# Rebalancing engine work in the RG-LRU splits and folding the residual base of the last expert's MoE sum into PSUM accumulation

A Trainium2 kernel in Tile, reviewed for correctness before it was run.

## The reference

~~~python
import math
import jax, jax.numpy as jnp
from jax import lax
import numpy as np
D_MODEL = 1024
BATCH = 1
SEQ = 512
DEPTH = 2
N_EVEN = (DEPTH + 1) // 2
N_ODD = DEPTH // 2
D_A = D_MODEL // 2
D_B = D_MODEL // 2
CONV_A = 31
CONV_B = 3
D_IN_EVEN = 2 * D_A + 3 * D_B
D_RNN = D_MODEL
RNN_BLOCK = 256
RNN_HEADS = D_RNN // RNN_BLOCK
CONV_C = 4
LRU_C = 8.0
N_EXPERTS = 16
N_EXPERT_GROUPS = 4
EXPERTS_PER_GROUP = N_EXPERTS // N_EXPERT_GROUPS
TOP_K = 2
D_EXPERT = D_MODEL
MOE_BLOCK = 128
LN_EPS = 1e-5
ALPHA = (2.0 * DEPTH) ** 0.25
BETA = (8.0 * DEPTH) ** -0.25
kernel_name = "hybrid_conformer_shortconv_rglru_grouped_moe_deepnorm"
def layer_norm(x, g, b):
    xf = x.astype(jnp.float32)
    mu = jnp.mean(xf, axis=-1, keepdims=True)
    var = jnp.mean(jnp.square(xf - mu), axis=-1, keepdims=True)
    y = (xf - mu) * lax.rsqrt(var + LN_EPS)
    return (y * g.astype(jnp.float32) + b.astype(jnp.float32)).astype(x.dtype)
def causal_depthwise_conv(x, w):
    k, c = w.shape
    return lax.conv_general_dilated(
        x, w[:, None, :].astype(x.dtype), window_strides=(1,), padding=[(k - 1, 0)],
        dimension_numbers=("NWC", "WIO", "NWC"), feature_group_count=c)
def conv_mixer(x, w_in, a_dw, a_dw_b, a_ln_g, a_ln_b, b_dw, w_out):
    u = jnp.einsum("bsd,de->bse", x, w_in)
    a_val, a_gate, b_b, b_c, b_x = jnp.split(
        u, [D_A, 2 * D_A, 2 * D_A + D_B, 2 * D_A + 2 * D_B], axis=-1)
    a = a_val * jax.nn.sigmoid(a_gate)
    a = causal_depthwise_conv(a, a_dw) + a_dw_b
    a = jax.nn.silu(layer_norm(a, a_ln_g, a_ln_b))
    bb = b_b * causal_depthwise_conv(b_c * b_x, b_dw)
    return jnp.einsum("bse,ed->bsd", jnp.concatenate([a, bb], axis=-1), w_out)
def _linear_recurrence_combine(c1, c2):
    a1, b1 = c1
    a2, b2 = c2
    return a1 * a2, a2 * b1 + b2
def rglru_mixer(x, w_in, c_dw, c_dw_b, w_gate_a, b_gate_a, w_gate_x, b_gate_x, lam, w_out):
    bsz, seq, _ = x.shape
    u = jnp.einsum("bsd,de->bse", x, w_in)
    y_branch, xr = jnp.split(u, 2, axis=-1)
    xr = causal_depthwise_conv(xr, c_dw) + c_dw_b
    xh = xr.reshape(bsz, seq, RNN_HEADS, RNN_BLOCK)
    r = jax.nn.sigmoid(jnp.einsum("bshi,hij->bshj", xh, w_gate_a) + b_gate_a)
    i = jax.nn.sigmoid(jnp.einsum("bshi,hij->bshj", xh, w_gate_x) + b_gate_x)
    r = r.reshape(bsz, seq, D_RNN).astype(jnp.float32)
    i = i.reshape(bsz, seq, D_RNN)
    log_a = -LRU_C * r * jax.nn.softplus(-lam.astype(jnp.float32))
    a = jnp.exp(log_a)
    mult = jnp.sqrt(-jnp.expm1(2.0 * log_a))
    b = mult * (i * xr).astype(jnp.float32)
    _, h = lax.associative_scan(_linear_recurrence_combine, (a, b), axis=1)
    out = jax.nn.gelu(y_branch) * h.astype(x.dtype)
    return jnp.einsum("bse,ed->bsd", out, w_out)
def route(xf, w_router, b_router):
    t = xf.shape[0]
    logits = (xf @ w_router + b_router).astype(jnp.float32)
    probs = jax.nn.softmax(logits, axis=-1)
    pg = probs.reshape(t, N_EXPERT_GROUPS, EXPERTS_PER_GROUP)
    group_score = lax.top_k(pg, TOP_K)[0].sum(-1)
    g_sel = jnp.argmax(group_score, axis=-1)
    p_in = jnp.take_along_axis(pg, g_sel[:, None, None], axis=1)[:, 0]
    top_p, top_i = lax.top_k(p_in, TOP_K)
    expert_idx = g_sel[:, None] * EXPERTS_PER_GROUP + top_i
    gates = top_p / jnp.sum(top_p, axis=-1, keepdims=True)
    return expert_idx, gates
def moe(x, w_router, b_router, w1, w3, w2):
    bsz, seq, d = x.shape
    t = bsz * seq
    xf = x.reshape(t, d)
    e_idx, gates = route(xf, w_router, b_router)
    n_assign = t * TOP_K
    e_flat = e_idx.reshape(n_assign)
    tok_flat = jnp.repeat(jnp.arange(t, dtype=jnp.int32), TOP_K)
    g_flat = gates.reshape(n_assign)
    order = jnp.argsort(e_flat)
    e_s, tok_s, g_s = e_flat[order], tok_flat[order], g_flat[order]
    counts = jnp.bincount(e_flat, length=N_EXPERTS)
    padded = (counts + MOE_BLOCK - 1) // MOE_BLOCK * MOE_BLOCK
    start = jnp.cumsum(counts) - counts
    pend = jnp.cumsum(padded)
    pstart = pend - padded
    dest = pstart[e_s] + jnp.arange(n_assign, dtype=jnp.int32) - start[e_s]
    n_blocks = -(-n_assign // MOE_BLOCK) + N_EXPERTS
    n_pad = n_blocks * MOE_BLOCK
    x_pad = jnp.zeros((n_pad, d), x.dtype).at[dest].set(xf[tok_s])
    block_expert = jnp.minimum(
        jnp.searchsorted(pend, jnp.arange(n_blocks, dtype=pend.dtype) * MOE_BLOCK, side="right"),
        N_EXPERTS - 1)
    def expert_block(args):
        xb, e = args
        hb = jax.nn.silu(xb @ w1[e]) * (xb @ w3[e])
        return hb @ w2[e]
    y_pad = lax.map(expert_block, (x_pad.reshape(n_blocks, MOE_BLOCK, d), block_expert))
    y = y_pad.reshape(n_pad, d)[dest] * g_s[:, None].astype(x.dtype)
    out = jnp.zeros((t, d), x.dtype).at[tok_s].add(y)
    return out.reshape(bsz, seq, d)
def setup_inputs(seed: int = 0) -> dict:
    key = jax.random.key(seed)
    ks = jax.random.split(key, 26)
    nrm = lambda k, shape, s: jax.random.normal(k, shape, jnp.float32) * s
    a0 = jax.random.uniform(ks[19], (N_ODD, D_RNN), jnp.float32, 0.9, 0.999)
    s0 = a0 ** (1.0 / LRU_C)
    lam = jnp.log(s0) - jnp.log1p(-s0)
    return {
        "x": nrm(ks[0], (BATCH, SEQ, D_MODEL), 1.0),
        "ln1_g": 1.0 + nrm(ks[1], (DEPTH, D_MODEL), 0.02),
        "ln1_b": nrm(ks[2], (DEPTH, D_MODEL), 0.02),
        "ln2_g": 1.0 + nrm(ks[3], (DEPTH, D_MODEL), 0.02),
        "ln2_b": nrm(ks[4], (DEPTH, D_MODEL), 0.02),
        "even_w_in": nrm(ks[5], (N_EVEN, D_MODEL, D_IN_EVEN), D_MODEL ** -0.5),
        "even_a_dw": nrm(ks[6], (N_EVEN, CONV_A, D_A), CONV_A ** -0.5),
        "even_a_dw_b": nrm(ks[7], (N_EVEN, D_A), 0.02),
        "even_a_ln_g": 1.0 + nrm(ks[8], (N_EVEN, D_A), 0.02),
        "even_a_ln_b": nrm(ks[9], (N_EVEN, D_A), 0.02),
        "even_b_dw": nrm(ks[10], (N_EVEN, CONV_B, D_B), CONV_B ** -0.5),
        "even_w_out": nrm(ks[11], (N_EVEN, D_A + D_B, D_MODEL), BETA * (D_A + D_B) ** -0.5),
        "odd_w_in": nrm(ks[12], (N_ODD, D_MODEL, 2 * D_RNN), D_MODEL ** -0.5),
        "odd_c_dw": nrm(ks[13], (N_ODD, CONV_C, D_RNN), CONV_C ** -0.5),
        "odd_c_dw_b": nrm(ks[14], (N_ODD, D_RNN), 0.02),
        "odd_w_gate_a": nrm(ks[15], (N_ODD, RNN_HEADS, RNN_BLOCK, RNN_BLOCK), RNN_BLOCK ** -0.5),
        "odd_b_gate_a": nrm(ks[16], (N_ODD, RNN_HEADS, RNN_BLOCK), 0.02),
        "odd_w_gate_x": nrm(ks[17], (N_ODD, RNN_HEADS, RNN_BLOCK, RNN_BLOCK), RNN_BLOCK ** -0.5),
        "odd_b_gate_x": nrm(ks[18], (N_ODD, RNN_HEADS, RNN_BLOCK), 0.02),
        "odd_lam": lam,
        "odd_w_out": nrm(ks[20], (N_ODD, D_RNN, D_MODEL), BETA * D_RNN ** -0.5),
        "w_router": nrm(ks[21], (D_MODEL, N_EXPERTS), D_MODEL ** -0.5),
        "b_router": nrm(ks[22], (N_EXPERTS,), 0.01),
        "moe_w1": nrm(ks[23], (DEPTH, N_EXPERTS, D_MODEL, D_EXPERT), D_MODEL ** -0.5),
        "moe_w3": nrm(ks[24], (DEPTH, N_EXPERTS, D_MODEL, D_EXPERT), D_MODEL ** -0.5),
        "moe_w2": nrm(ks[25], (DEPTH, N_EXPERTS, D_EXPERT, D_MODEL), BETA * D_EXPERT ** -0.5),
    }
def reference(x, ln1_g, ln1_b, ln2_g, ln2_b, even_w_in, even_a_dw, even_a_dw_b, even_a_ln_g,
              even_a_ln_b, even_b_dw, even_w_out, odd_w_in, odd_c_dw, odd_c_dw_b, odd_w_gate_a,
              odd_b_gate_a, odd_w_gate_x, odd_b_gate_x, odd_lam, odd_w_out, w_router, b_router,
              moe_w1, moe_w3, moe_w2):
    for layer in range(DEPTH):
        j = layer // 2
        if layer % 2 == 0:
            m = conv_mixer(x, even_w_in[j], even_a_dw[j], even_a_dw_b[j], even_a_ln_g[j],
                           even_a_ln_b[j], even_b_dw[j], even_w_out[j])
        else:
            m = rglru_mixer(x, odd_w_in[j], odd_c_dw[j], odd_c_dw_b[j], odd_w_gate_a[j],
                            odd_b_gate_a[j], odd_w_gate_x[j], odd_b_gate_x[j], odd_lam[j],
                            odd_w_out[j])
        x = layer_norm(ALPHA * x + m, ln1_g[layer], ln1_b[layer])
        f = moe(x, w_router, b_router, moe_w1[layer], moe_w3[layer], moe_w2[layer])
        x = layer_norm(ALPHA * x + f, ln2_g[layer], ln2_b[layer])
    return x
_drawn_inputs = setup_inputs
def setup_inputs(seed=0):
    import zlib
    import numpy as np
    out = dict(_drawn_inputs(seed))
    spreads = {}
    factors = {'even_a_ln_g': 3.03, 'even_a_ln_b': 4.335, 'odd_b_gate_a': 32.962, 'odd_b_gate_x': 8.0}
    for name, (base, spread) in spreads.items():
        noise = np.random.default_rng([zlib.crc32(name.encode()), seed]).standard_normal(out[name].shape)
        drawn = base * np.exp(spread * noise) if base else spread * noise
        out[name] = __import__('jax').numpy.asarray(drawn.astype(out[name].dtype))
    for name, factor in factors.items():
        out[name] = (out[name] * factor).astype(out[name].dtype)
    return out
~~~

## The kernel before

This version passed the check below.

Parts that the change does not touch are left out, as marked.

~~~python
import math
from collections import deque
from contextlib import ExitStack
import concourse.bass as bass
import concourse.tile as tile
from concourse import mybir
from concourse.bass import ds
from concourse.masks import make_identity
from concourse._compat import with_exitstack
F32 = mybir.dt.float32
F32R = mybir.dt.float32r
BF = mybir.dt.bfloat16
I32 = mybir.dt.int32
AF = mybir.ActivationFunctionType
OP = mybir.AluOpType
AX = mybir.AxisListType
P = 128
T = 512
NT = T // P
D = 1024
KD = D // P
HALF = 512
E = 16
NG = 4
EPG = E // NG
EPS = 1e-5
ALPHA = 4.0 ** 0.25
LRU_C = 8.0
NV = 21
NW = 12
FIXED = 2
SMALL = (2, 5, 8, 11, 13)
BIG = [q for q in range(FIXED, E) if q not in SMALL]
ROOM = [64 if q in SMALL else 96 if q in BIG[3:] else P for q in range(E)]
def pt(ap, p=P):
    return ap.rearrange("(k p) n -> p k n", p=p)
class Stream:
# ... lines 38 to 58 left out
    def plan_half(self, w, m, j, c):
# ... lines 60 to 62 left out
        self.plan(4, src if w.ranked else src(), True)
    def plan_experts(self, ws, halves=True):
        n = len(ws)
        for e, w in enumerate(ws):
# ... lines 67 to 79 left out
    def pump(self, cap=None):
        cap = self.cap if cap is None else cap
        while self.queue and self.used() + 1 + self.queue[0][2] <= cap:
# ... lines 83 to 88 left out
            raw = self.tile(big, n, F32, f"raw{self.loads % self.raws}" if self.raws < 99 else "raw")
# ... lines 90 to 93 left out
    def split(self):
# ... lines 95 to 101 left out
        wh, wl = self.tile(big, n, F32R, f"wh{i}"), self.tile(big, n, F32R, f"wl{i}")
# ... lines 103 to 134 left out
class Weights:
    def __init__(self, k, layer, place):
        self.k, self.layer, self.place, self.ranked, self.reg = k, layer, place, place >= FIXED, None
    def __call__(self, name):
# ... lines 139 to 150 left out
class Small:
# ... lines 152 to 162 left out
    def rows_in(self, xe):
        self.xs = self.turned(xe, "xs")
    def unit(self, ps, stat, w, first, last, after=None):
        for i in range(2):
            for h in range(2):
# ... lines 168 to 185 left out
    def turn(self, h):
        if h == 0:
            self.hts = self.turned(self.hm, "hts")
    def w2(self, j):
        if j == 0:
            self.ys = self.k.bank()
        self.unit(self.ys, self.hts[2 * j:2 * j + 2], self.ws.get(), j == 0, j == 3)
class Block:
# ... lines 194 to 203 left out
    def rows_in(self, xe):
# ... lines 205 to 211 left out
        if self.plain:
# ... lines 213 to 216 left out
            self.rest = lambda: [self.k.hilo(t[:, 0, 4 * h:4 * h + 4], t[:, 1, 4 * h:4 * h + 4], f[:, 4 * h:4 * h + 4])
                                 for h in range(2)]
    def unit(self, pss, stat, w, first, last, after=None):
        if len(w) == 1:
            for i in range(2):
# ... lines 222 to 251 left out
    def turn(self, h):
# ... lines 253 to 255 left out
        for i in range(4):
            self.hts[4 * h + i] = (m[0][:, i], m[1][:, i])
    def w2(self, j):
        if j == 0:
            self.ys = [self.k.bank(s=f"p1{h}") for h in range(2)]
# ... lines 261 to 266 left out
class Trunk:
    def __init__(self, ctx, tc, I, out, dbg=None):
        self.tc, self.nc, self.I, self.out = tc, tc.nc, I, out
        self.dbg = dbg or {}
        self.cp = ctx.enter_context(tc.tile_pool(name="consts", bufs=1))
        self.vp = ctx.enter_context(tc.tile_pool(name="vp", bufs=NV))
        self.rp = ctx.enter_context(tc.tile_pool(name="rows", bufs=1))
        self.wp = ctx.enter_context(tc.tile_pool(name="wp", bufs=NW))
        self.sp = ctx.enter_context(tc.tile_pool(name="small", bufs=3))
        self.pp = ctx.enter_context(tc.tile_pool(name="psum", bufs=8, space=bass.MemoryType.PSUM))
# ... lines 277 to 283 left out
    def take(self, pool, shape, dt, s, tag):
        if self.kept is None:
            return pool.tile(list(shape), dt, name=self.nm(s), tag=tag)
        key = (tag, s, tuple(shape))
        if key not in self.kept:
            self.kept[key] = pool.tile(list(shape), dt, name=self.nm(s), tag=tag)
# ... lines 290 to 304 left out
    def R(self, which, s="r"):
        return self.take(self.rp, [P, D], F32, s, which)
    def bank(self, shape=(P, HALF), s="b"):
        ps = self.take(self.pp, (P, HALF), F32, s, "b")
        n = math.prod(shape[1:])
# ... lines 310 to 314 left out
    def C(self, shape, dt=F32, s="c"):
        n = self.nm(s)
        return self.cp.tile(shape, dt, name=n, tag=n)
    def S(self, shape, dt=F32, s="s", bufs=3):
        return self.sp.tile(shape, dt, name=self.nm(s), tag=s, bufs=bufs)
    def hilo(self, hi, lo, src, act=True):
        if act:
            self.nc.scalar.activation(hi, src, AF.Copy)
# ... lines 323 to 422 left out
    def stats(self, parts):
# ... lines 424 to 426 left out
        return self.moments(st[:, 0:len(parts)])
    def moments(self, st):
        nc = self.nc
        mv = self.S([P, 5], F32, "mv", bufs=4)
# ... lines 431 to 433 left out
        return mv
    def halves(self, z, n=HALF):
        return [z[:, h * n:(h + 1) * n] for h in range(2)]
    def turn_half(self, xs):
# ... lines 438 to 477 left out
    def project_half(self, ps, xT, w, half):
        c = slice(half * 2 * P, (half + 1) * 2 * P)
        self.mm3(ps[:, c], [((w[0][:, k], w[1][:, k]), (xT[k][0][:, c], xT[k][1][:, c])) for k in range(KD)])
    def project_first(self, xT, get, halves):
        ws = []
        halves[0](lambda: ws.append(get()))
# ... lines 484 to 494 left out
    def out_weights(self, n):
        for _ in range(min(n, len(self.wo_left))):
            self.wo[self.wo_left.pop(0)] = self.ws.get()
    def out_part(self, t, ks, mix, first, last, hs=(0, 1)):
        nc = self.nc
        if first:
# ... lines 501 to 515 left out
    def out_all(self, seq, ks, mix, g, b, ops):
        ws = self.ws
        B, A = ks[:4], ks[4:]
# ... lines 519 to 559 left out
    def out_sum(self, t, h):
# ... lines 561 to 565 left out
        v.scalar_tensor_tensor(q, self.xrows[t][h], ALPHA, self.po[t][h], op0=OP.mult, op1=OP.add)
        v.bn_stats(st[:, h], q)
    def out_finish(self, t):
        for h in range(2):
            self.out_sum(t, h)
        self.out_done(t)
    def out_done(self, t):
        z, st = self.z[t]
        self.z[t] = z, self.moments(st)
        del self.xrows[t], self.po[t]
    def plan_even(self):
# ... lines 577 to 581 left out
        ks = self.korder(0)
        for idx, c in enumerate(self.order0):
            self.ws.plan_cols(self.I["even_w_in"][0], c)
            if 15 <= idx < 19:
                self.ws.plan_rows(self.I["even_w_out"][0], ks.pop(0))
        for k in ks:
            self.ws.plan_rows(self.I["even_w_out"][0], k)
    def korder(self, layer):
        return list(range(KD)) if layer else [4, 5, 6, 7, 0, 1, 2, 3]
    def conv_mixer(self, xT, first, prm, hook):
        nc, ws = self.nc, self.ws
        W_A, B_A, W_B = 0, 31, 34
# ... lines 594 to 596 left out
        def conv_v(i, av):
            acc = self.bank()
            nc.scalar.activation(acc, av, AF.Identity, bias=prm[:, i, B_A:B_A + 1],
                                 scale=prm[:, i, W_A + 30:W_A + 31])
            o = acc
            for s in list(range(2, 31)) + [1]:
# ... lines 603 to 608 left out
        def conv_g(i, av):
            acc = self.W([P, T], F32, "cacc")
            nc.scalar.activation(acc, av, AF.Identity, bias=prm[:, i, B_A:B_A + 1],
                                 scale=prm[:, i, W_A + 30:W_A + 31])
            self.conv[i] = acc
            for s in range(1, 31):
                tmp = self.W([P, T], F32, "ctmp")
                nc.scalar.activation(tmp[:, 0:T - s], av[:, 0:T - s], AF.Copy, scale=prm[:, i, 30 - s:31 - s])
                nc.gpsimd.tensor_tensor(acc[:, s:], acc[:, s:], tmp[:, 0:T - s], op=OP.add)
                yield
        def taps(n):
            while n > 0 and (active or todo):
                while todo and len(active) < 2:
                    active.append(todo.popleft())
                g = active.pop(0)
                try:
                    next(g)
# ... lines 626 to 630 left out
        pend = {}
        for idx, c in enumerate(self.order0):
            hook(idx)
            ps = first.pop(0) if first else self.project_in(xT, ws.get())
            if 15 <= idx < 19:
                self.out_weights(1)
            if c < 4:
                pend["val"] = ps
            elif c < 8:
                i = c - 4
                av = self.W([P, T], F32, "av")
                nc.scalar.activation(av, ps, AF.Sigmoid)
                nc.vector.tensor_tensor(av, av, pend.pop("val"), op=OP.mult)
                if i == 1:
                    side = conv_g(i, av)
                else:
                    todo.append(conv_v(i, av))
            elif c >= 16:
                i = c - 16
                cx = pend.pop("c")
                nc.vector.tensor_tensor(cx, cx, ps, op=OP.mult)
                y = self.W([P, T], F32, "by")
# ... lines 653 to 657 left out
            elif c >= 12:
                pend["c"] = self.W([P, T], F32, "cc")
                nc.scalar.activation(pend["c"], ps, AF.Copy)
            else:
                i = c - 8
                y = pend.pop("y")
                nc.vector.tensor_tensor(y, y, ps, op=OP.mult)
                m = self.V([P, 2, T], F32R, "mixb")
                self.hilo(m[:, 0], m[:, 1], y, False)
                self.mixb[4 + i] = m
            taps(6 if idx < 12 else 5)
# ... lines 669 to 675 left out
    def even_out(self, prm, g, b, meanwhile):
        nc = self.nc
        G_A, BE_A = 32, 33
        nt, am = {}, {}
        def norm(t):
            ps = self.bank()
            for i in range(4):
                nc.tensor.transpose(ps[:, i * P:(i + 1) * P], self.conv[i][:, t * P:(t + 1) * P], self.ident)
            mv = self.stats([ps])
            nt[t] = self.W([P, HALF], F32, "nt")
            nc.vector.tensor_scalar(nt[t], ps, mv[:, 0:1], mv[:, 3:4], op0=OP.subtract, op1=OP.mult)
        def back(t):
            ps = self.bank([P, 4, P])
            for i in range(4):
                nc.tensor.transpose(ps[:, i], nt[t][:, i * P:(i + 1) * P], self.ident)
            sl = self.W([P, 4, P], F32, "sl")
            for i in range(4):
                nc.scalar.activation(sl[:, i], ps[:, i], AF.Silu,
                                     bias=prm[:, i, BE_A:BE_A + 1], scale=prm[:, i, G_A:G_A + 1])
            am[t] = self.V([P, 2, 4, P], F32R, "mixa")
            self.hilo(am[t][:, 0], am[t][:, 1], sl)
        def mix(k, t):
            if k < 4:
# ... lines 699 to 702 left out
    def plan_odd(self):
# ... lines 704 to 707 left out
        for s in self.order1:
# ... lines 709 to 716 left out
            elif s[0] == "o":
                ws.plan_rows(I["odd_w_out"][0], ks.pop(0))
        for k in ks:
            ws.plan_rows(I["odd_w_out"][0], k)
# ... lines 721 to 725 left out
        nc.vector.memset(t[:, 2], math.e)
        nc.gpsimd.tensor_tensor(t[:, 3], t[:, 2], t[:, 1], op=OP.pow)
        nc.vector.tensor_scalar(t[:, 4], t[:, 3], 2.0, None, op0=OP.add)
        nc.vector.reciprocal(t[:, 4], t[:, 4])
        nc.vector.tensor_tensor(t[:, 4], t[:, 3], t[:, 4], op=OP.mult)
        nc.vector.tensor_tensor(t[:, 5], t[:, 4], t[:, 4], op=OP.mult)
        nc.vector.memset(t[:, 6], 1.0 / 19.0)
        for c in range(17, 0, -2):
            nc.vector.tensor_tensor(t[:, 6], t[:, 6], t[:, 5], op=OP.mult)
            nc.vector.tensor_scalar(t[:, 6], t[:, 6], 1.0 / c, None, op0=OP.add)
        nc.vector.tensor_tensor(t[:, 6], t[:, 6], t[:, 4], op=OP.mult)
        nc.vector.tensor_scalar(t[:, 7], t[:, 0], 0.0, LRU_C / 2, op0=OP.max, op1=OP.mult)
        nc.vector.scalar_tensor_tensor(t[:, 7], t[:, 6], LRU_C, t[:, 7], op0=OP.mult, op1=OP.add)
        self.lsc = self.C([P, n])
        nc.vector.tensor_copy(self.lsc, t[:, 7])
    def rglru_mixer(self, xT, first, wa, prm, hook):
        nc, ws, v, lsc = self.nc, self.ws, self.nc.vector, self.lsc
        W_C, B_C, B_GA, B_GX = 0, 4, 5, 6
        hs, self.mixo = {}, {}
        xc, xch = {}, {}
        wg = {0: [wa]}
        ys, work = {}, deque()
        def recurrence(h, tp, t1):
            hv = self.V([P, 2, T], F32, "hv")
            for i in range(2):
                v.tensor_scalar(tp[i], tp[i], 1.0, None, op0=OP.add)
                for c in self.halves(tp[i], T // 2):
                    v.reciprocal(c, c)
                    yield 1.8
                aa = self.W([P, T], F32, "aa")
                v.tensor_scalar(aa, tp[i], 2.0, -1.0, op0=OP.mult, op1=OP.add)
                v.tensor_tensor(t1[i], t1[i], tp[i], op=OP.mult)
                v.tensor_tensor_scan(hv[:, i], aa, t1[i], 0.0, op0=OP.mult, op1=OP.add)
                hs[2 * h + i] = hv[:, i]
                yield 1.8
        def finish(c):
            y = ys.pop(c)
            v.tensor_tensor(y, y, hs.pop(c), op=OP.mult)
            m = self.V([P, 2, T], F32R, "mixo")
            self.hilo(m[:, 0], m[:, 1], y, False)
            self.mixo[c] = m
        credit = [0.0]
        def spend(budget):
            credit[0] += budget
            while credit[0] > 0:
                c = len(self.mixo)
                if c in ys and c in hs:
                    finish(c)
                    credit[0] -= 1.3
                elif work:
                    cost = next(work[0], None)
                    if cost is None:
                        work.popleft()
                    else:
                        credit[0] -= cost
                else:
                    credit[0] = 0.0
        def gates(h):
            tp, t1 = [], []
            for i in range(2):
                j = 2 * h + i
                got = []
                for w, bias in ((wg[h // 2][0], B_GA), (wg[h // 2][1], B_GX)):
                    wh, wl = w
                    c0, k0 = i * P, 2 * (h % 2)
                    ps = self.bank()
                    self.mm3(ps, [((wh[:, k0 + q, c0:c0 + P], wl[:, k0 + q, c0:c0 + P]), xch[2 * h + q])
                                  for q in range(2)])
                    s = self.W([P, T], F32, "gt")
                    nc.scalar.activation(s, ps, AF.Sigmoid, bias=prm[:, j, bias:bias + 1])
                    got.append(s)
                nc.scalar.activation(got[0], got[0], AF.Tanh, scale=lsc[:, j:j + 1])
                nc.gpsimd.tensor_tensor(got[1], got[1], xc.pop(j), op=OP.mult)
                tp.append(got[0])
                t1.append(got[1])
            for i in range(2):
                s = self.W([P, T], F32, "sq")
                nc.scalar.activation(s, tp[i], AF.Sqrt, scale=4.0)
                nc.gpsimd.tensor_tensor(t1[i], t1[i], s, op=OP.mult)
            work.append(recurrence(h, tp, t1))
        self.out_begin(self.korder(1))
        for pos, item in enumerate(self.order1):
            kind, n = item[0], int(item[1:] or 0)
            hook(item)
            if kind == "x":
                ps = first.pop(0) if first else self.project_in(xT, ws.get())
                x = self.W([P, T], F32, "xc")
                nc.scalar.activation(x, ps, AF.Identity, bias=prm[:, n, B_C:B_C + 1],
                                     scale=prm[:, n, W_C + 3:W_C + 4])
                for s in range(1, 4):
                    v.scalar_tensor_tensor(x[:, s:], ps[:, 0:T - s], prm[:, n, W_C + 3 - s:W_C + 4 - s],
                                           x[:, s:], op0=OP.mult, op1=OP.add)
                xc[n] = x
                m = self.V([P, 2, T], F32R, "xch")
                self.hilo(m[:, 0], m[:, 1], x, False)
                xch[n] = (m[:, 0], m[:, 1])
                spend(1.5)
            elif kind == "y":
                ps = self.project_in(xT, ws.get())
                y = self.W([P, T], F32, "gy")
                nc.scalar.activation(y, ps, AF.Gelu_apprx_tanh)
                ys[n] = y
                spend(4.0)
            elif kind in "ai":
                if item != "a0":
                    wg.setdefault(n, []).append(ws.get())
            elif kind == "g":
                gates(n)
                if n % 2:
                    wg.pop(n // 2)
                spend(3.0)
            else:
                self.out_weights(1)
        spend(1000)
    def out_end(self, t, g, b):
        ws = self.ws
        ws.cap = 24
        ws.pump()
        for h in range(2):
            self.out_sum(t, h)
            self.router_turn(t, h)
        self.out_done(t)
        for h in range(2):
            self.router_logits(t, h)
        self.router_tile(t, g, b, True)
        def meanwhile():
            ws.ahead()
            ws.cap = 30
            ws.pump()
        self.route(meanwhile)
    def odd_out(self, g, b):
        def mix(k, t):
            return tuple(self.mixo[k][:, j, t * P:(t + 1) * P] for j in range(2))
        seq = ("c12 B0 B1 B2 G3 w1 H3 c20 A0 f0 R A1 f1 r0 A2 f2 r1 c22 X2 r2 c24 L2 Y2")
        self.out_all(seq, self.korder(1), mix, g, b, {})
    def router_begin(self):
        self.lg = self.bank([P, NT, E])
        self.logit = self.S([P, NT, E], F32, "pos", bufs=1)
        self.x1d, self.yd = self.rows.pop(0)
    def dram_rows(self):
        nc = self.nc
# ... lines 867 to 878 left out
    def router_turn(self, t, h):
        nc = self.nc
        if h == 0:
            self.zT = self.V([P, KD, P], F32, "zT")
        z, ps = self.z[t][0], self.bank()
        for i in range(4):
            k = 4 * h + i
            nc.tensor.transpose(ps[:, i * P:(i + 1) * P], z[:, k * P:(k + 1) * P], self.ident)
        nc.scalar.activation(self.zT[:, 4 * h:4 * h + 4].rearrange("p k n -> p (k n)"), ps, AF.Copy)
    def router_logits(self, t, h):
        for k in range(4 * h, 4 * h + 4):
            self.nc.tensor.matmul(self.lg[:, t], self.zT[:, k], self.wr[:, k], start=(k == 0), stop=(k == KD - 1))
    def router_tile(self, t, g, b, last=False):
        nc, v = self.nc, self.nc.vector
        if not last:
            for h in range(2):
                self.router_turn(t, h)
            for h in range(2):
                self.router_logits(t, h)
        x1, mv = self.z.pop(t)
        mean, rstd = mv[:, 0:1], mv[:, 3:4]
        def logits():
            q = self.logit[:, t]
            v.scalar_tensor_tensor(q, self.lb[:, 0], mean, self.lg[:, t], op0=OP.mult, op1=OP.add)
            v.scalar_tensor_tensor(q, q, rstd, self.lb[:, 1], op0=OP.mult, op1=OP.add)
        parts = list(zip(self.halves(x1), self.halves(g), self.halves(b)))
        for q, gh, bh in parts[0:1 if last else 2]:
            v.scalar_tensor_tensor(q, q, mean, gh, op0=OP.subtract, op1=OP.mult)
            v.scalar_tensor_tensor(q, q, rstd, bh, op0=OP.mult, op1=OP.add)
        if last:
            q, gh, bh = parts[1]
            v.scalar_tensor_tensor(mv[:, 4:5], mean, -1.0, rstd, op0=OP.mult, op1=OP.mult)
            nc.scalar.activation(q, q, AF.Identity, bias=mv[:, 4:5], scale=rstd)
            nc.gpsimd.tensor_tensor(q, q, gh, op=OP.mult)
            nc.gpsimd.tensor_tensor(q, q, bh, op=OP.add)
        logits()
        nc.gpsimd.dma_start(self.x1d[t * P:(t + 1) * P], x1)
    def route(self, meanwhile):
# ... lines 917 to 944 left out
        for i in range(2):
            v.tensor_tensor(tg(d[:, :, i:i + 1]), tg(l[:, :, i:i + 1]), topb, op=OP.subtract)
        nc.scalar.activation(d, d, AF.Tanh, scale=0.5)
        meanwhile()
        v.tensor_tensor(e2, lm, b(l[:, :, 1:2], EPG), op=OP.is_equal)
# ... lines 950 to 966 left out
        ab = ab.rearrange("p (t g) e -> p t (g e)", g=NG)
        ps = self.bank([P, 2, NT, E])
        nc.tensor.matmul(ps[:, 0], self.tri, ab, start=True, stop=False)
        for t in range(1, NT):
            nc.tensor.matmul(ps[:, 0, t:], self.ones, ab[:, 0:NT - t], start=False, stop=(t == NT - 1))
        for t in range(NT):
            nc.tensor.matmul(ps[:, 1, 0], self.ones, ab[:, t], start=(t == 0), stop=(t == NT - 1))
        self.pos = self.S([P, NT, E], F32, "pos", bufs=1)
        v.scalar_tensor_tensor(self.pos, ps[:, 0], 1.0, ab, op0=OP.add, op1=OP.mult)
# ... lines 976 to 993 left out
    def gates_out(self):
# ... lines 995 to 1006 left out
        for c in (3, 4, 5):
            part = self.aux[:, :, :, c]
            v.tensor_copy(part, g)
            if c < 5:
                v.tensor_tensor(g, g, part, op=OP.subtract)
    def rank(self):
        nc, v = self.nc, self.nc.vector
# ... lines 1014 to 1029 left out
    def by_place(self, dst, src):
        v = self.nc.vector
        n = [P, NT // 2, E, E]
        for c in (slice(0, NT // 2), slice(NT // 2, NT)):
            w = self.bank().rearrange("p (t q e) -> p t q e", t=NT // 2, q=E)
            v.tensor_tensor(w, src[:, c, None].broadcast_to(n), self.sel[:, None].broadcast_to(n), op=OP.mult)
            v.tensor_reduce(dst[:, c], w, axis=AX.X, op=OP.add)
    def extra_blocks(self):
# ... lines 1038 to 1041 left out
        v.tensor_reduce(cnt[:, 1], w, axis=AX.X, op=OP.add)
        v.tensor_tensor(cnt[:, 1], cnt[:, 1], self.room, op=OP.subtract)
        v.tensor_scalar(cnt[:, 4], cnt[:, 1], 0.0, None, op0=OP.is_gt)
        for m in (1, 2, 3):
# ... lines 1046 to 1051 left out
    def one_hot(self, pos, eng=None, small=False):
        S = self.W([P, NT, P], BF, "S")
# ... lines 1054 to 1057 left out
    def slot_rows(self, hot, aux, small, tokens=None):
        nc, v = self.nc, self.nc.vector
        n = len(hot)
        ps = self.bank([P, n, 7])
        c0, c1 = (0, 7) if tokens is None else (3, 7) if tokens else (0, 3)
        for i, S in enumerate(hot):
            for t in range(NT):
                nc.tensor.matmul(ps[:, i, c0:c1], S[:, t], aux[i](t)[:, c0:c1], start=(t == 0), stop=(t == NT - 1))
        if tokens:
            ii, u = tokens
# ... lines 1068 to 1103 left out
    def scatter(self, ys, slot, small=False, room=P):
        nc = self.nc
        y = self.R("out", "y")
        if small:
            y = y[:, 0:HALF]
            nc.scalar.activation(y, ys, AF.Identity, scale=slot[1])
        else:
            for h in range(2):
                nc.scalar.activation(y[:, h * HALF:(h + 1) * HALF], ys[h], AF.Identity, scale=slot[1])
            y, slot = y[0:room], (0, 0, slot[2][0:room])
        nc.gpsimd.indirect_dma_start(
# ... lines 1115 to 1117 left out
    def moe(self, layer, loaded):
# ... lines 1119 to 1131 left out
        self.rank()
        ws.open, ws.total, ws.cap = True, True, 32
        ws.pump()
        nxt = Block(self, ws, plain=True)
        nxt.rows_in(xe)
        self.choice()
# ... lines 1138 to 1142 left out
        self.gates_out()
        nxt.w1(2)
        nxt.w1(3)
        slots[0], = self.slot_rows([hot0], [aux(0)], [False], first)
        fill([1, 2, 3], hot)
        hot = []
        xe = self.gather(slots[1], 1 in SMALL, rows)
        for e in range(E):
            cur, last = nxt, e == E - 1
            if e < 12:
                q = e // 4 * 4 + 4 + 2 * (e % 4)
                if e % 4 < 2:
                    hot += [self.one_hot(self.pos[:, :, i], nc.gpsimd, i in SMALL) for i in (q, q + 1)]
                if e % 4 == 2:
                    q = e // 4 * 4 + 4
                    fill(list(range(q, q + 4)), hot)
                    hot = []
            if e == E - 2:
                ws.cap = 16
            if e:
                cur.w1(1)
                cur.w1(2)
                if last:
                    self.base_begin()
                cur.w1(3)
            cur.w3(0)
            if e == 1:
                self.extra_blocks()
            if e == 4:
                self.nextra = nc.values_load(self.ni[0:1, 0:1], min_val=0, max_val=32)
            cur.w3(1)
            cur.w3(2)
            if not last:
                nxt = Small(self, ws) if e + 1 in SMALL else Block(self, ws, 4 if e == E - 2 else 2)
                nxt.rows_in(xe)
                if e + 2 < E:
                    xe = self.gather(slots[e + 2], e + 2 in SMALL, rows)
            ws.later = []
            cur.w3(3)
            cur.turn(0)
            ws.lows()
            if last:
                cur.turn(1)
            else:
                nxt.w1(0, ws.next(), lambda h: h or cur.turn(1))
                ws.ahead()
            cur.w2(0)
            if last:
                loaded()
                self.base_sum(0)
            cur.w2(1)
            if e == E - 2:
                self.place_rows(slots[E - 1][0])
            if last:
                break
            cur.w2(2)
            cur.w2(3)
            self.scatter(cur.ys, slots.pop(e), cur.small, ROOM[e])
            if e == E - 2:
                with tc.If(self.nextra > 0):
                    it = self.S([P, 1], F32, "it", bufs=1)
                    nc.vector.memset(it, 0.0)
                    self.kept = {}
                    with tc.For_i(0, self.nextra, 1):
                        self.extra(layer, it)
                    self.kept = None
        gate = slots[E - 1][1]
        self.share(0, cur.ys[0], gate)
        for t in (1, 2):
            self.base_sum(t)
        ws.lead = 1
        cur.w2(2)
        self.base_sum(3)
        ws.lead = 0
        for t in range(NT):
            self.total_mm(t, 0)
        cur.w2(3)
        for t in range(2):
            self.total_half(t, 0)
        self.share(1, cur.ys[1], gate)
        for t in range(2):
            self.total_mm(t, 1)
        for t in range(2, NT):
            self.total_half(t, 0)
            self.total_mm(t, 1)
        ws.total, ws.open, ws.cap = False, False, 10
        ws.lead = 4
        ws.later = []
        ws.ahead()
    def place_rows(self, tok):
        nc = self.nc
        it = self.W([P, T], F32, "it")
        nc.gpsimd.iota(it, pattern=[[1, T]], base=0, channel_multiplier=0, allow_small_or_imprecise_dtypes=True)
        self.place = self.W([P, T], F32R, "place")
        tf = self.S([P, 1], F32, "tok", bufs=1)
        nc.vector.tensor_copy(tf, tok)
        nc.vector.tensor_scalar(self.place, it, tf, None, op0=OP.is_equal)
    def base_begin(self):
        nc = self.nc
        self.bz, self.bp, self.yhl, self.bst = [], {}, {}, {}
        for t in range(NT):
            z = self.V([P, D], F32, "az")
            nc.gpsimd.dma_start(z, self.x1d[t * P:(t + 1) * P])
            y = self.V8([P, 2, D], F32, "ay")
            nc.gpsimd.dma_start(y, self.yd[2 * t * P:2 * (t + 1) * P].rearrange("(p k) d -> p k d", k=2))
            self.bz.append((z, y))
        for _, y in self.bz:
            nc.gpsimd.tensor_tensor(y[:, 0], y[:, 0], y[:, 1], op=OP.add)
    def base_sum(self, t):
        z, y = self.bz[t]
        self.nc.vector.scalar_tensor_tensor(z, z, ALPHA, y[:, 0], op0=OP.mult, op1=OP.add)
        self.bz[t] = z
    def share(self, h, ps, gate):
        hi, lo = self.W([P, HALF], F32R, "yh"), self.W([P, HALF], F32R, "yl")
        self.nc.scalar.activation(hi, ps, AF.Copy, scale=gate)
        self.nc.vector.scalar_tensor_tensor(lo, ps, gate, hi.bitcast(F32), op0=OP.mult, op1=OP.subtract)
        self.yhl[h] = (hi, lo)
    def total_mm(self, t, h):
        ps = self.bp[t, h] = self.bank()
        for i, q in enumerate(self.yhl[h]):
            self.nc.tensor.matmul(ps, self.place[:, t * P:(t + 1) * P], q, start=(i == 0), stop=(i == 1))
    def total_half(self, t, h):
        if h == 0:
            self.bst[t] = self.S([P, 2, 6], F32, "bst", bufs=4)
        z = self.halves(self.bz[t])[h]
        self.nc.vector.tensor_tensor(z, z, self.bp.pop((t, h)), op=OP.add)
        self.nc.vector.bn_stats(self.bst[t][:, h], z)
    def total(self, t):
        self.total_half(t, 1)
        return self.halves(self.bz[t]), self.moments(self.bst.pop(t))
    def extra(self, layer, it):
        nc, v, I = self.nc, self.nc.vector, self.I
        f = self.S([P, 3, E], F32, "xf", bufs=1)
        g = self.S([P, 5], F32, "xg", bufs=1)
        v.tensor_scalar(f[:, 0], self.cum, it, None, op0=OP.is_le)
        v.tensor_reduce(g[:, 0:1], f[:, 0], axis=AX.X, op=OP.add)
        v.tensor_tensor(f[:, 0], f[:, 0], self.cum, op=OP.mult)
        v.tensor_reduce(g[:, 1:2], f[:, 0], axis=AX.X, op=OP.max)
        v.tensor_scalar(g[:, 3:4], g[:, 0:1], -1.0, float(E), op0=OP.mult, op1=OP.add)
        v.tensor_scalar(f[:, 1], self.desc, g[:, 3:4], None, op0=OP.is_equal)
        v.tensor_tensor(f[:, 2], f[:, 1], self.room, op=OP.mult)
        v.tensor_reduce(g[:, 4:5], f[:, 2], axis=AX.X, op=OP.add)
        v.tensor_tensor(g[:, 2:3], g[:, 1:2], it, op=OP.subtract)
        v.tensor_scalar(g[:, 2:3], g[:, 2:3], float(P), g[:, 4:5], op0=OP.mult, op1=OP.subtract)
        v.tensor_scalar(it, it, 1.0, None, op0=OP.add)
        v.tensor_tensor(f[:, 2], f[:, 1], self.cnt[:, 3], op=OP.mult)
        v.tensor_reduce(g[:, 0:1], f[:, 2], axis=AX.X, op=OP.add)
        ei = self.S([P, 1], I32, "xei", bufs=1)
        v.tensor_copy(ei, g[:, 0:1])
        er = nc.gpsimd.value_load(ei[0:1, 0:1], min_val=0, max_val=E - 1)
        t = self.W([P, NT, E], F32, "xp")
        v.tensor_tensor(t, self.pos, f[:, 1:2].broadcast_to([P, NT, E]), op=OP.mult)
        pos = self.S([P, NT], F32, "xpos", bufs=1)
        v.tensor_reduce(pos, t, axis=AX.X, op=OP.add)
        v.tensor_scalar(pos, pos, g[:, 2:3], None, op0=OP.add)
        ax = self.W([P, NT, 7, E], F32, "xax")
        v.tensor_tensor(ax.rearrange("p t c e -> p (t c) e"),
                        self.auxT(), f[:, 1:2].broadcast_to([P, NT * 7, E]), op=OP.mult)
        af = self.S([P, NT, 7], F32, "xaf", bufs=1)
        v.tensor_reduce(af, ax, axis=AX.X, op=OP.add)
        a6 = self.S([P, NT, 7], BF, "xa6", bufs=1)
        v.tensor_copy(a6, af)
        slot, = self.slot_rows([self.one_hot(pos)], [lambda t: a6[:, t]], [False])
        xe = self.gather(slot)
        st = Stream(self, 4, nc.gpsimd, 3, 2)
        st.lead = 1
        w = {n: I[n][layer][ds(er, 1)].rearrange("o k n -> (o k) n") for n in ("moe_w1", "moe_w3", "moe_w2")}.get
        st.plan_experts([Chosen(w)], False)
        st.pump()
        b = Block(self, st)
        b.rows_in(xe)
        for step in (b.w1, b.w3, b.turn, b.w2):
            for j in range(2 if step == b.turn else 4):
                step(j)
# ... lines 1317 to 1323 left out
def build(ctx, tc, I, out, dbg=None, stop=None):
# ... lines 1325 to 1350 left out
    def half(h, weights=None):
        for b, ps in enumerate(k.turn_half(xt[2 * h:2 * h + 2])):
            k.split_half(xT, ps, b, h)
            if b == 1 and weights:
# ... lines 1355 to 1358 left out
    first, xT = k.project_first(xT, ws.get, (lambda w: half(0, w), lambda: half(1)))
    ws.lead = 2
    ws.ahead()
    prm, prm1 = k.C([P, 4, 37]), k.C([P, KD, 14])
    steps, rows = [], []
    def hook(idx):
# ... lines 1365 to 1378 left out
        if idx in (8, 10):
            next(steps[0])
            ws.lead = 3
        if idx == 12:
            ws.lead = 2
            ws.low(nc.gpsimd, nc.vector)
        if idx == 14:
            ws.cap = 10
        if idx == 19:
            ws.lead = 0
    k.conv_mixer(xT, first, prm, hook)
    xT = None
    g1 = k.bcast_rows(I["ln1_g"][0], "g1")
    b1 = k.bcast_rows(I["ln1_b"][0], "b1")
    ws.low(nc.vector)
    ws.lead, ws.cap = 0, 13
    k.rows_begin(I["x"][0])
    ws.pump()
# ... lines 1397 to 1402 left out
    def normalise(t):
        pss, mv = mvs[t]
        nc.vector.scalar_tensor_tensor(mv[:, 4:5], mv[:, 0:1], -1.0, mv[:, 3:4], op0=OP.mult, op1=OP.mult)
        n = k.V([P, D], F32, "n2")
        for q, ps in zip(k.halves(n), pss):
            nc.scalar.activation(q, ps, AF.Identity, bias=mv[:, 4:5], scale=mv[:, 3:4])
        ns.append(n)
    for t in range(NT + 1):
# ... lines 1411 to 1415 left out
    ws.lows()
    ws.lead = 1
    turned = [k.turn_half(ns[2 * h:2 * h + 2]) for h in range(2)]
    wa = []
# ... lines 1420 to 1433 left out
    def second():
        half(1)
        ws.low(nc.vector)
        ws.lead = 2
        ws.ahead()
    first, xT = k.project_first(xT, get, (lambda w: half(0, w), second))
    ws.lead = 2
    g2 = k.bcast_rows(I["ln2_g"][0], "g2")
    b2 = k.bcast_rows(I["ln2_b"][0], "b2")
# ... lines 1443 to 1450 left out
    def hook(item):
        if item == "x3":
            ws.lead = 3
            steps.append(k.router_weights(prm1[:, :, 11:12], prm1[:, :, 13:14]))
            next(steps[0])
# ... lines 1456 to 1459 left out
        if item == "y3":
            ws.lead = 2
        if item == "y6":
            ws.lead, ws.cap = 1, 4
        if item == "y4":
            late.append(k.bcast_rows(I["ln1_g"][1], "g1"))
# ... lines 1466 to 1495 left out
_INS = ['x', 'ln1_g', 'ln1_b', 'ln2_g', 'ln2_b', 'even_w_in', 'even_a_dw', 'even_a_dw_b', 'even_a_ln_g',
# ... lines 1497 to 1499 left out
_OUT = ((1, 512, 1024), 'float32')
def kernel(**inputs):
# ... lines 1502 to 1508 left out
    for name in _INS:
        a = _np.ascontiguousarray(inputs[name])
        arrays[f"in_{name}_dram"] = a
        aps[name] = nc.dram_tensor(f"in_{name}_dram", a.shape, _mybir.dt.from_np(a.dtype), kind="ExternalInput").ap()
    shape, dtype = _OUT
    out = nc.dram_tensor("out_0_dram", shape, _mybir.dt.from_np(_np.dtype(dtype)), kind="ExternalOutput").ap()
# ... lines 1515 to 1519 left out
~~~

## The change

The change takes load off the vector engine at two busy places. In the RG-LRU mixer, the high parts of the float32r splits move to ScalarE, and the low part of the mixed output moves to GpSimd. At the end of the MoE, the base (ALPHA times the residual rows plus the scattered expert outputs) enters a PSUM bank through an identity matmul. The last expert's share is accumulated on top, so the layer-norm statistics and the normalisation read the sum straight from PSUM.

~~~diff
--- before.py
+++ after.py
@@ -761,9 +761,10 @@
         def finish(c):
             y = ys.pop(c)
             v.tensor_tensor(y, y, hs.pop(c), op=OP.mult)
             m = self.V([P, 2, T], F32R, "mixo")
-            self.hilo(m[:, 0], m[:, 1], y, False)
+            nc.scalar.activation(m[:, 0], y, AF.Copy)
+            nc.gpsimd.tensor_tensor(m[:, 1], y, m[:, 0].bitcast(F32), op=OP.subtract)
             self.mixo[c] = m
         credit = [0.0]
         def spend(budget):
             credit[0] += budget
@@ -816,9 +817,9 @@
                     v.scalar_tensor_tensor(x[:, s:], ps[:, 0:T - s], prm[:, n, W_C + 3 - s:W_C + 4 - s],
                                            x[:, s:], op0=OP.mult, op1=OP.add)
                 xc[n] = x
                 m = self.V([P, 2, T], F32R, "xch")
-                self.hilo(m[:, 0], m[:, 1], x, False)
+                self.hilo(m[:, 0], m[:, 1], x)
                 xch[n] = (m[:, 0], m[:, 1])
                 spend(1.5)
             elif kind == "y":
                 ps = self.project_in(xT, ws.get())
@@ -1178,8 +1179,10 @@
                 if e + 2 < E:
                     xe = self.gather(slots[e + 2], e + 2 in SMALL, rows)
             ws.later = []
             cur.w3(3)
+            if last:
+                self.base_add()
             cur.turn(0)
             ws.lows()
             if last:
                 cur.turn(1)
@@ -1188,9 +1191,8 @@
                 ws.ahead()
             cur.w2(0)
             if last:
                 loaded()
-                self.base_sum(0)
             cur.w2(1)
             if e == E - 2:
                 self.place_rows(slots[E - 1][0])
             if last:
@@ -1207,25 +1209,29 @@
                         self.extra(layer, it)
                     self.kept = None
         gate = slots[E - 1][1]
         self.share(0, cur.ys[0], gate)
-        for t in (1, 2):
-            self.base_sum(t)
         ws.lead = 1
         cur.w2(2)
+        ws.lead = 0
+        for t in range(2):
+            for h in range(2):
+                self.base_mm(t, h)
+        self.base_sum(2)
+        cur.w2(3)
         self.base_sum(3)
-        ws.lead = 0
-        for t in range(NT):
+        self.base_mm(2, 0)
+        self.base_mm(2, 1)
+        for t in range(3):
             self.total_mm(t, 0)
-        cur.w2(3)
-        for t in range(2):
-            self.total_half(t, 0)
+        self.base_mm(3, 0)
+        self.total_mm(3, 0)
         self.share(1, cur.ys[1], gate)
-        for t in range(2):
-            self.total_mm(t, 1)
-        for t in range(2, NT):
-            self.total_half(t, 0)
-            self.total_mm(t, 1)
+        self.total_mm(0, 1)
+        self.total_mm(1, 1)
+        self.base_mm(3, 1)
+        self.total_mm(2, 1)
+        self.total_mm(3, 1)
         ws.total, ws.open, ws.cap = False, False, 10
         ws.lead = 4
         ws.later = []
         ws.ahead()
@@ -1245,10 +1251,17 @@
             nc.gpsimd.dma_start(z, self.x1d[t * P:(t + 1) * P])
             y = self.V8([P, 2, D], F32, "ay")
             nc.gpsimd.dma_start(y, self.yd[2 * t * P:2 * (t + 1) * P].rearrange("(p k) d -> p k d", k=2))
             self.bz.append((z, y))
-        for _, y in self.bz:
+    def base_add(self):
+        nc = self.nc
+        for z, _ in self.bz[:2]:
+            nc.scalar.activation(z, z, AF.Copy, scale=ALPHA)
+        for t, (z, y) in enumerate(self.bz):
             nc.gpsimd.tensor_tensor(y[:, 0], y[:, 0], y[:, 1], op=OP.add)
+            if t < 2:
+                nc.gpsimd.tensor_tensor(z, z, y[:, 0], op=OP.add)
+                self.bz[t] = z
     def base_sum(self, t):
         z, y = self.bz[t]
         self.nc.vector.scalar_tensor_tensor(z, z, ALPHA, y[:, 0], op0=OP.mult, op1=OP.add)
         self.bz[t] = z
@@ -1256,21 +1269,20 @@
         hi, lo = self.W([P, HALF], F32R, "yh"), self.W([P, HALF], F32R, "yl")
         self.nc.scalar.activation(hi, ps, AF.Copy, scale=gate)
         self.nc.vector.scalar_tensor_tensor(lo, ps, gate, hi.bitcast(F32), op0=OP.mult, op1=OP.subtract)
         self.yhl[h] = (hi, lo)
+    def base_mm(self, t, h):
+        ps = self.bp[t, h] = self.bank()
+        self.nc.tensor.matmul(ps, self.ident, self.halves(self.bz[t])[h], start=True, stop=False)
     def total_mm(self, t, h):
-        ps = self.bp[t, h] = self.bank()
+        ps = self.bp[t, h]
         for i, q in enumerate(self.yhl[h]):
-            self.nc.tensor.matmul(ps, self.place[:, t * P:(t + 1) * P], q, start=(i == 0), stop=(i == 1))
-    def total_half(self, t, h):
+            self.nc.tensor.matmul(ps, self.place[:, t * P:(t + 1) * P], q, start=False, stop=(i == 1))
         if h == 0:
             self.bst[t] = self.S([P, 2, 6], F32, "bst", bufs=4)
-        z = self.halves(self.bz[t])[h]
-        self.nc.vector.tensor_tensor(z, z, self.bp.pop((t, h)), op=OP.add)
-        self.nc.vector.bn_stats(self.bst[t][:, h], z)
+        self.nc.vector.bn_stats(self.bst[t][:, h], ps)
     def total(self, t):
-        self.total_half(t, 1)
-        return self.halves(self.bz[t]), self.moments(self.bst.pop(t))
+        return [self.bp.pop((t, h)) for h in range(2)], self.moments(self.bst.pop(t))
     def extra(self, layer, it):
         nc, v, I = self.nc, self.nc.vector, self.I
         f = self.S([P, 3, E], F32, "xf", bufs=1)
         g = self.S([P, 5], F32, "xg", bufs=1)
~~~

## The check

The check is the build for the chip, then a run in the instruction-level simulator with its race detector on. The run must end, and the outputs must be finite and agree with the reference within bounds. The ways it can end:

A. it passes
B. a data race: two accesses to the same memory (SBUF, PSUM or DRAM) that nothing orders, a PSUM bank conflict among them
C. a semaphore race: a wait that different increments can meet, or an increment or clear that is not ordered with a wait and can change what the wait sees
D. deadlock or hang: instructions wait on each other for ever, whether the build finds the cycle, the simulator stops, or the run times out
E. NaN or inf turns up in an output or on the way
F. wrong values: finite, but they differ from the reference by more than the check allows
G. a read of memory that was never written or still holds another tile's data, or an access out of bounds
H. the build refuses the kernel: no space, an operand or instruction that the hardware rules do not allow, or a check of the builder such as low-precision accumulation
I. the chip stops the program with an error

## The review, before the run

**PSUM banks.** This is the main risk, because `total` now hands out eight banks where it handed out SBUF halves. The pool has `bufs=8` and one tag "b".

- `share(0, cur.ys[0], gate)` is the last reader of `ys[0]`, so that bank is free before the new sequence needs it.
- After `cur.w2(2)`, `ys[1]` holds one bank. The four `base_mm` calls for t=0,1 make five.
- `base_mm(2, 0)` and `base_mm(2, 1)` make seven, and `base_mm(3, 0)` makes eight.
- `base_mm(3, 1)` comes after `share(1, cur.ys[1], gate)`, which frees `ys[1]`, so it takes the eighth bank. The count never reaches nine.
- `share(1)` reads what `w2(3)` writes, and `w2(3)` precedes `base_mm(3, 1)` on the PE, so there is likely no cycle.
- For layer 0, `normalise` reads both banks of a tile on ScalarE and writes SBUF `n2`. `turn_half` allocates its banks only after that loop, so the eight banks drain.

**Accumulation groups.** Each (t, h) owns a whole bank. `base_mm` writes all 128 partitions and 512 columns with `start=True, stop=False`. Both share matmuls then use `start=False`, and the second one stops. The PSUM page of the Trainium skill says a starting matmul clears the written-bits of its own bank only, so eight open groups do not disturb each other. All eight pairs appear once in `base_mm` and once in `total_mm`, always in that order.

**Base tiles.**
- `base_begin` runs between `w1(2)` and `w1(3)`, so `self.bz` exists when `base_add` runs after `cur.w3(3)`.
- For t=0,1 the entry becomes `z` after the ScalarE scale and two GpSimd adds. Assigning `self.bz[t]` inside `enumerate` replaces only the current index.
- For t=2,3 the entry stays a pair until `base_sum(t)`, which precedes `base_mm(t, ...)` in both cases.
- Nothing calls `base_sum` for 0 or 1 any more.

**Slots.** `y` for t=3 now lives past `w2(3)` in program order. Its release needs only its DMAs, the GpSimd add and one vector instruction. None of these reads a later weight tile, so a slot cycle is unlikely. The `z` tiles are released earlier than before.

**Operand rules.**
- `self.ident` already transposes F32 data, and `z` is F32, so the identity matmul has matching operands. It has 512 columns, which is one bank.
- `bn_stats` reads 512 PSUM elements on VectorE, which may read PSUM. `bst` has four buffers for four live tiles.
- In `finish`, GpSimd reads `y` (a W tile) and `m[:, 0]` (a V tile), both in SBUF.

**RG-LRU.** `finish` writes the high part before the GpSimd subtract reads it, and Tile orders the two. `xch` now takes the default ScalarE route of `hilo`, which `mixa` already uses. The low part corrects whichever rounding the high part had.

**Numerics.** The identity product carries `z` through an fp32 matmul, and PSUM adds in fp32. For t=0,1 the multiply-add in one instruction becomes a scale followed by an add. Router decisions could notice only a near-tie. Zero-times-NaN through the identity would need a non-finite base, and such a base would already have broken the earlier version.

**Least trusted place.** This is the unshown consumer of `total` after layer 1. If it sends those halves to GpSimd, or normalises them in place and stores them by DMA, it would now fail. The skill's PSUM page bars both GpSimd and DMA from PSUM. The shown consumer names its inputs `pss` and `ps` and writes a separate tile, which suggests the interface suits PSUM tiles. The unshown body of `loaded()` could hold a bank only if it kept one open across the tail, and nothing visible does so.

Chances: A 80%, B 1%, C 1%, D 4%, E 1%, F 3%, G 1%, H 8%, I 1%.

Forecast: A

## The result

The version passed the check. It also gave the right result on a Trainium2 chip.

## Which parts matter

Each of these was run through the same check:

- the change without its part at lines 765 to 765 (from `self.hilo(m[:, 0], m[:, 1], y, False)`) of the kernel before: passed the check
- the change without its part at lines 820 to 820 (from `self.hilo(m[:, 0], m[:, 1], x, False)`) of the kernel before: passed the check

## Why

**Bank count at the MoE tail.** The PSUM pool is opened with `bufs=8`, and `bank()` gives every tile the tag "b". In code order `self.share(0, cur.ys[0], gate)` reads `ys[0]` for the last time before any base bank is taken.

From then on the count is:
- `ys[1]` is 1.
- The four `base_mm` calls for tiles 0 and 1 make 5.
- `self.base_mm(2, 0)` and `self.base_mm(2, 1)` make 7.
- `self.base_mm(3, 0)` makes 8.

`self.share(1, cur.ys[1], gate)` then reads `ys[1]` for the last time. `self.base_mm(3, 1)` stands below it and takes the freed bank, so the count stays at eight.

A slip that would break this is to open all eight base banks above the first write of `ys[1]`. That write would need a ninth bank. A base bank is released only after its statistics and normalisation, which need `yhl[1]`, which comes from `ys[1]`. That is a cycle (not run).

**One accumulation group per bank.** `base_mm` opens with `start=True, stop=False`. Both matmuls in `total_mm` use `start=False, stop=(i == 1)`, on the bank found by `ps = self.bp[t, h]`. Every pair (t, h) appears once in each list, with the base first.

Keeping the earlier `start=(i == 0)` would overwrite the base and leave only the last expert's share. On the chip that would be finite and wrong, and the chip would raise no error for it (not run).

**Base values.** For tiles 0 and 1, `base_add` scales `z` by ALPHA on ScalarE, then adds `y[:, 0]` on GpSimd and stores the single tile in `self.bz[t]`. Tiles 2 and 3 stay pairs until `self.base_sum(2)` and `self.base_sum(3)`, and each call precedes the matching `base_mm`. The old `base_sum` calls for 0 and 1 are gone. One left behind would find a single tile where it unpacks a pair (not run).

**Readers of the finished bank.** `bn_stats` on VectorE reads `ps` after the group stops. The shown `normalise` reads a bank on ScalarE with `bias=mv[:, 4:5], scale=mv[:, 3:4]`. In `total`, `mv` comes from `moments`, which needs the statistics of both halves. So the two engines' reads of one bank are ordered by data.

**RG-LRU splits.** In `finish`, GpSimd reads `y` and `m[:, 0]`. `y` is a W tile named "gy" and `m` is a V tile, so neither is in PSUM. The subtraction uses the high part as written (`m[:, 0].bitcast(F32)`), so the low part covers whatever rounding ScalarE made. The run without the part at line 765 passed, and so did the run without the part at line 820. The pass therefore depends on neither move taken alone; no run of the changed kernel drops both.

**What is not settled.** No run of the changed kernel leaves out the MoE tail, so its safety rests on the full pass, the chip run and the lines above. The body of `loaded()`, the code linking `total` to `mvs`, and the last layer's consumer are left out of the print. The pass shows that the code after `total` accepts PSUM tiles and that `loaded()` does not upset the tail, but not how. Nothing measures how much rounding the fp32 identity product adds, only that the result stays within bounds.

## On a chip

A simulator pass leaves open whether state or timing on silicon differs. The Trainium skill's PSUM page says that written-bits survive from earlier kernels and that two engines meeting in one bank and quadrant raise an error. By the code each group here starts with `start=True` and the shown readers of a bank are ordered, and the reported run on a Trainium2 chip was right.

## The review in hindsight

The forecast was right. The deciding step was the bank count, taken to its peak: "`base_mm(3, 1)` comes after `share(1, cur.ys[1], gate)`, which frees `ys[1]`, so it takes the eighth bank." Checking that each (t, h) has one opening matmul before its two accumulating ones closed the other large risk, an overwritten base.

The place it trusted least, the consumer of `total` in left-out lines, could not be closed from the print. Giving that doubt the largest part of the remaining weight, under H, was reasonable.

There are two small gaps. The finished banks are read by VectorE in `bn_stats` and by ScalarE in `normalise`, and the review gave no line that orders those two reads. The line was available: the activation takes its scale and bias from `mv`, and `mv` depends on the statistics of both halves. On slots, it noted that `y` for tile 3 lives longer, but `y` for tile 2 also moved, from above `cur.w2(2)` to below it. Neither gap changes the verdict.

## What to carry to other kernels

When a change moves a sum from SBUF into PSUM, count live banks line by line to the peak, including banks still held by the matmuls that feed the sum. Check that the opening matmul carries the only start flag in its bank and quadrants while the group is open and that every later one of the group accumulates. Then follow the new PSUM tiles to every reader: GpSimd and DMA cannot touch PSUM, and two engines reading one bank and quadrant need an order between them. Operands of work moved to GpSimd need the same check for their memory space.
